# A change to a kernel

A Trainium2 kernel in raw Bass. Each change is traced through the code before it is run; then its result is given, and at the end why.

## The inputs

From the reference program:

~~~python
D_MODEL = 1024
BATCH = 1
SEQ = 2048
DEPTH = 1
D_MIX = D_MODEL
D_A = D_MIX // 4
D_B = D_MIX // 4
D_C = D_MIX // 2
A_HEADS = 4
A_HEAD_DIM = D_A // A_HEADS
SGU_CHUNK = 128
CONV_WIDTH = 31
C_HEADS = 4
C_HEAD_DIM = D_C // C_HEADS
HGRN_CHUNK = 64
LN_EPS = 1e-5
DEEPNORM_ALPHA = (2 * DEPTH) ** 0.25
DEEPNORM_BETA = (8 * DEPTH) ** -0.25
SPLIT_SIZES = (D_A, D_A, D_A, D_B, D_B, D_B, D_C, D_C, D_C, D_C)
D_IN = 3 * D_A + 3 * D_B + 4 * D_C
_first_inputs = first_inputs
_narrow_inputs = first_inputs
D_MIX_2 = D_MODEL
POOL_WINDOWS = (2, 4, 8, 16)
N_POOL_GROUPS = len(POOL_WINDOWS)
POOL_WIDTH = D_MIX_2 // 4
POOL_GROUP = POOL_WIDTH // N_POOL_GROUPS
DIFF_WIDTH = D_MIX_2 // 2
DIFF_HEAD_DIM = 64
DIFF_HEADS = DIFF_WIDTH // (2 * DIFF_HEAD_DIM)
SB_WIDTH = D_MIX_2 - POOL_WIDTH - DIFF_WIDTH
SB_HEAD_DIM = 64
SB_HEADS = SB_WIDTH // SB_HEAD_DIM
D_IN_2 = POOL_WIDTH + 3 * DIFF_WIDTH + 3 * SB_WIDTH
D_FF = -(-(8 * D_MODEL) // (3 * 256)) * 256
Q_BLOCK = 128
def setup_inputs(seed=0):
    out = dict(first_inputs(seed))
    for name, value in second_inputs(seed + 1).items():
        if name != "x":
            out[name + "_2"] = value
    return out
def setup_inputs(seed=0):
    import zlib
    import numpy as np
    out = dict(_drawn_inputs(seed))
    spreads = {}
    factors = {'lam_q2_2': 64.0, 'lam_k2_2': 64.0}
    for name, (base, spread) in spreads.items():
        noise = np.random.default_rng([zlib.crc32(name.encode()), seed]).standard_normal(out[name].shape)
        drawn = base * np.exp(spread * noise) if base else spread * noise
        out[name] = __import__('jax').numpy.asarray(drawn.astype(out[name].dtype))
    for name, factor in factors.items():
        out[name] = (out[name] * factor).astype(out[name].dtype)
    return out
~~~

## The kernel

This version passes the check below. Parts that the changes do not touch are left out, as marked.

~~~python
import math
from contextlib import ExitStack
import concourse.bass as bass
from concourse import mybir
F32 = mybir.dt.float32
F32R = mybir.dt.float32r
ALU = mybir.AluOpType
ACT = mybir.ActivationFunctionType
AX = mybir.AxisListType
P = 128
S = 2048
D = 1024
KB = D // P
TG = 512
NTG = S // TG
NT = S // P
class Own:
    def __init__(self, eng, sem, base=0):
        self.eng, self.sem, self.base, self.n = eng, sem, base, 0
# ... lines 20 to 22 left out
    def wait(self, back=0):
        self.eng.wait_ge(self.sem, self.base + (self.n - back))
def stage(nc, build, tag, *args):
    with ExitStack() as c:
        used = []
        def sems(name):
            used.append(c.enter_context(nc.semaphore(name)))
            return used[-1]
        build(nc, sems, *([tag] if tag else []), *args)
        with nc.Block() as block:
            for n, engine in enumerate((block.sync, block.scalar, block.vector, block.gpsimd)):
                @engine
                def _(eng):
# ... lines 36 to 39 left out
def make_identity(gp, tile, sem):
    gp.memset(tile[:, :], 0.0).then_inc(sem, 1)
    gp.wait_ge(sem, 1)
    gp.affine_select(out=tile[:, :], in_=tile[:, :], compare_op=ALU.not_equal, fill=1.0, base=0,
                     pattern=[[-1, P]], channel_multiplier=1).then_inc(sem, 1)
C_HEADS = 4
# ... lines 46 to 56 left out
def front_jobs():
    jobs = [("p1", g, b) for g in range(NTG) for b in range(P1B)]
# ... lines 59 to 62 left out
QK_AT = {b: n for n, b in enumerate((2, 3, 4, 5, 6, 7, 8, 9, 14, 15, 16, 17))}
V_AT = {b: n for n, b in enumerate((10, 11, 12, 13, 18, 19))}
def out_kind(stage_, g, b):
    if stage_ == "m1":
        return "m1"
    return "plain" if stage_ == "p1" or b < 2 else "v" if b in V_AT else "qk"
def front_order(jobs):
    slots = [[[] for _ in range(3)] for _ in jobs]
    before = [[] for _ in jobs]
    def spread(units, start, stop):
        for n, unit in enumerate(units):
            at = start + (stop - start) * n // len(units)
            slots[at // 3][at % 3].append(unit)
    M1A, M1B = 4 * P1B, 4 * P1B + 16 + 2 * P2B
    for x in range(1, 4):
        spread([("xf", x * 8 + k) for k in range(8)], 3 * (P1B * (x - 1) + 16), 3 * (P1B * x - 1))
    spread([("xf", 32 + k) for k in range(8)], 3 * (M1A - 16), 3 * (M1A - 3))
    spread([("xf", 40 + k) for k in range(8)], 3 * M1A + 1, 3 * (M1A + 8) - 2)
    spread([("xf", 48 + k) for k in range(8)], 3 * (M1B - 16), 3 * (M1B - 3))
    spread([("xf", 56 + k) for k in range(8)], 3 * M1B + 1, 3 * (M1B + 8) - 2)
    for g in range(NTG):
        at = P1B * g
        before[at + 7].append(("sg_load", g))
        spread([("sg", g, n) for n in range(2)], 3 * (at + 9), 3 * (at + 12))
        before[at + 13].append(("cv_load", g))
        end = at + (33 if g < 3 else 25)
        spread([("cv_gate", g)] + [("cv_taps", g, n) for n in range(0, TAPS)], 3 * (at + 14), 3 * end)
        spread([("cv_norm", g, n) for n in range(3)], 3 * end, 3 * end + 6)
    def turn(c, start, stop):
        before[start // 3].append(("hg_load", c))
        spread([("hg", c, n) for n in range(13)], start + 3, stop)
    for c in range(8):
        turn(c, 3 * 30 + c * 29, 3 * 30 + (c + 1) * 29)
    for c in range(8):
        turn(8 + c, 3 * (M1A + 1) + c * 20, 3 * (M1A + 1) + (c + 1) * 20)
    for pair, m in enumerate((M1A, M1B)):
        for t in range(8):
            n1 = 3 * (m + 8 + t)
            first = 3 * (m + 9) + t * 4 if t < 4 else 3 * (m + 16) + (t - 4) * 8
            for n in range(4):
                at = max(first + n * (2 if t < 4 else 3), n1 + 3 + n)
                slots[at // 3][at % 3].append(("ln", pair * 8 + t, n))
    for j, job in enumerate(jobs[:-1]):
        if out_kind(*job) == "v":
            slots[j + 1][0].append(("turn_v", j))
    order = []
    for j in range(len(jobs)):
        order.append(("begin", j))
        order += before[j]
        for part in range(3):
            order.append(("mm", j, part))
            order += slots[j][part]
    return order + [("begin", len(jobs)), ("turn_v", len(jobs) - 1), ("begin", len(jobs) + 1)]
def front(nc, sems, a, xT, w1, w2, x1, uT, qk_hi, qk_lo, vC, h1T, y1C):
    jobs = front_jobs()
    order = front_order(jobs)
    J = len(jobs)
# ... lines 120 to 123 left out
    for j, (stage_, x, _) in enumerate(jobs):
        operand.append(operand[-1] + (jobs[j - 1][:2] != (stage_, x)) if j else 0)
    end_of = {x: j + 1 for j, x in enumerate(operand)}
    first_of = {x: j for j, x in reversed(list(enumerate(operand)))}
    kinds = [out_kind(*job) for job in jobs]
    act_count, m1_count, qk_count, v_count = ([0] for _ in range(4))
    result_at, results, stores = [], [], [[0] * RES]
    for j, x in enumerate(kinds):
        act_count.append(act_count[-1] + (x != "m1"))
        m1_count.append(m1_count[-1] + (x == "m1"))
        qk_count.append(qk_count[-1] + (x == "qk"))
        v_count.append(v_count[-1] + (x == "v"))
        result_at.append(len(results))
        results += {"m1": [], "plain": [True], "qk": [True, True], "v": [False, True]}[x]
        stores.append([sum(results[slot::RES]) for slot in range(RES)])
    LN_OPERANDS = {6: 0, 7: 1, 10: 2, 11: 3}
    x_loads = [x for x in range(12) if x not in LN_OPERANDS]
    load_of = {x: n for n, x in enumerate(x_loads)}
    dve_of = {t: m1_count[j + 1] for j, (stage_, n, t) in enumerate(jobs) if stage_ == "m1" and n % 2}
    ln_operand = {g: x for x, g in LN_OPERANDS.items()}
    qk_before = [0]
    for j, x in enumerate(kinds):
        qk_before += [qk_count[j + 1]] * (result_at[j + 1] - result_at[j] if j + 1 < J else len(results) - result_at[j])
    turned_results = [n for n, x in enumerate(results) if not x]
    with ExitStack() as c:
        def sb(name, shape, dt=F32):
            return c.enter_context(nc.sbuf_tensor(f"fr_{name}", shape, dt))
        def ps(name, shape):
            return c.enter_context(nc.psum_tensor(f"fr_{name}", shape, F32))
# ... lines 153 to 178 left out
        hg_qd, hg_k, hg_scores, hg_vp, hg_kp, hg_state, hg_o = (
            sb(f"hg_{m}", [P, C_HEADS, P]) for m in ("qd", "k", "scores", "vp", "kp", "state", "o"))
# ... lines 181 to 183 left out
        lb_in, lb, one_less_lb, norm = (sb(n, [P, C_HEADS]) for n in ("lb_in", "lb", "one_less_lb", "norm"))
# ... lines 185 to 199 left out
        sg_w_loaded, sg_w_turned, sg_w_copied, sg_w_ready = (sem(f"sg_w_{n}") for n in ("loaded", "turned", "copied", "ready"))
        sg_loaded, sg_turned, sg_normed, sg_mixed, sg_y, sg_stored = (sem(f"sg_{n}") for n in ("loaded", "turned", "normed", "mixed", "y", "stored"))
# ... lines 202 to 212 left out
        def x_source(x, k):
            stage_, n, _ = jobs[first_of[x]]
            if stage_ == "p1":
# ... lines 216 to 227 left out
        def chunk(j):
            stage_, _, n = jobs[j]
            return w1[n] if stage_ == "p1" else w2[n] if stage_ == "p2" else y1C[n]
        @block.gpsimd
        def _(gp):
# ... lines 233 to 240 left out
            for n, m in enumerate(HALF):
                view = hg_mask[:, n, :].rearrange("p (j u) -> p j u", u=2 * m)
                blocks = P // (2 * m)
                for pattern, cm, base in (([[-2 * m, blocks], [0, 2 * m]], 1, 0), ([[2 * m, blocks], [0, 2 * m]], -1, m - 1),
                                          ([[0, blocks], [1, 2 * m]], 0, -m)):
                    gp.wait_ge(consts, at)
                    gp.affine_select(out=view, in_=view, compare_op=ALU.is_ge, fill=0.0, base=base,
# ... lines 248 to 250 left out
            gp.affine_select(out=sg_wT[:, :, :], in_=sg_wT[:, :, :], compare_op=ALU.is_ge, fill=0.0, base=0,
# ... lines 252 to 283 left out
            for kind, *of in order:
# ... lines 285 to 296 left out
        def _(sp):
            def load_chunk(j):
                if j >= 2:
                    sp.wait_ge(w_lo_done, j - 1)
                stage_, _, t = jobs[j]
                if stage_ == "m1":
# ... lines 303 to 310 left out
            def load_residual(t):
# ... lines 312 to 314 left out
                else:
                    sp.wait_ge(sg_stored, 32 * NTG)
                    sp.wait_ge(cv_stored, 32 * NTG)
# ... lines 318 to 321 left out
            def store(j):
                stage_, g, b = jobs[j]
                n, t = result_at[j], slice(g * TG, (g + 1) * TG)
                if kinds[j] == "plain":
                    sp.wait_ge(act_out, act_count[j + 1])
                    to = h1_rows[:, b, t] if stage_ == "p1" else uT_rows[:, b, t]
# ... lines 328 to 333 left out
            def store_v(j):
                _, g, b = jobs[j]
# ... lines 336 to 363 left out
            for tile, v in ((cv_bias[:, :], "conv_b"), (cv_vec[:, 0, :], "conv_ln_g"), (cv_vec[:, 1, :], "conv_ln_b"),
                            (lb_in[:, :], "hgrn_lb"), (norm[:, :], "hgrn_norm_g")):
# ... lines 366 to 372 left out
            for kind, *of in order:
# ... lines 374 to 426 left out
        def _(pe):
# ... lines 428 to 534 left out
            def norm_unit(t, step):
                if step == 3:
# ... lines 537 to 539 left out
                    else:
                        pe.wait_ge(cv_scaled, NTG)
# ... lines 542 to 549 left out
            for kind, *of in order:
                if kind == "begin" and of[0] < J:
                    begin(*of)
                elif kind == "mm":
# ... lines 554 to 565 left out
        def _(act):
# ... lines 567 to 577 left out
            def evacuate(j):
                stage_, _, b = jobs[j]
# ... lines 580 to 583 left out
                act.activation(to, bank[j % BANKS][:, :], FIRST_ACTS[b] if stage_ == "p1" else COPY).then_inc(act_out, 1)
# ... lines 585 to 589 left out
            def conv_norm(g, step):
# ... lines 591 to 593 left out
                elif step == 1:
                    act.wait_ge(cv_var, g + 1)
                    act.activation(cv_rstd, c_ps[1][:, :], ACT.Sqrt, bias=eps_in[:, 0:1]).then_inc(cv_rooted, 1)
                    act.wait_ge(cv_scaled, g + 1)
                    for b in range(2):
                        m = act.activation(cv_glu[:, b, :], cv_sum[:, b, :], SILU, scale=cv_vec[:, 0, b:b + 1], bias=cv_vec[:, 1, b:b + 1])
                    m.then_inc(cv_act, 1)
            def hgrn_unit(n, step):
                f, g = hg_f[n % 2], hg_g[n % 2]
                if step == 0:
# ... lines 604 to 606 left out
                    for head in range(C_HEADS):
                        m = act.activation(f[:, head, :], f[:, head, :], ACT.Identity, scale=one_less_lb[:, head:head + 1], bias=lb[:, head:head + 1])
# ... lines 609 to 612 left out
                    act.activation(hg_k[:, :, :], f[:, :, :], COPY, scale=-1.0, bias=1.0).then_inc(k_ready, 1)
                    for head in range(C_HEADS):
                        m = act.activation(g[:, head, :], g[:, head, :], COPY, scale=norm[:, head:head + 1])
# ... lines 616 to 624 left out
                elif step == 11:
# ... lines 626 to 628 left out
                    for head in range(C_HEADS):
                        m = act.activation(hg_kp[:, head, :], o_ps[:, head, :], ACT.Square, scale=P ** -0.5, accum_out=hg_ms[:, head:head + 1])
                    m.then_inc(ms_ready, 1)
            def norm_unit(t, step):
                b = t % 2
                if step == 0:
# ... lines 635 to 637 left out
                    act.activation(h[b][:, :], z[:, t % 8, :], COPY, accum_out=stat[:, b, 0:1]).then_inc(summed, 1)
                elif step == 1:
                    act.wait_ge(mean_ready, t + 1)
                    act.activation(h[b][:, :], z[:, t % 8, :], ACT.Square, bias=stat[:, b, 1:2], accum_out=stat[:, b, 2:3]).then_inc(centred, 1)
                elif step == 2:
                    act.wait_ge(x1_ready, t + 1)
                    act.activation(h[b][:, :], z[:, t % 8, :], ACT.Square, accum_out=stat[:, b, 4:5]).then_inc(squared, 1)
# ... lines 645 to 657 left out
            for kind, *of in order:
# ... lines 659 to 669 left out
        def _(dve):
# ... lines 671 to 678 left out
            def begin(j):
                if 1 <= j <= J and kinds[j - 1] == "m1":
                    _, n, t = jobs[j - 1]
# ... lines 682 to 830 left out
            for kind, *of in order:
# ... lines 832 to 850 left out
LAM_INIT = 0.8 - 0.6 * math.exp(-0.3 * 0)
# ... lines 852 to 856 left out
CHUNKS = ((0, 8), (8, 16), (16, 22))
def back_jobs():
    jobs = []
    for g in range(NTG):
        jobs += [("m2", g, n, g * 4 + t) for n in range(2) for t in range(4)]
        for c, (f0, f1) in enumerate(CHUNKS):
            jobs += [(stage_, g, c, f) for f in range(f0, f1) for stage_ in ("gate", "up")]
            jobs += [("m3", g, c, n) for n in range(KB)]
    return jobs
def back_units():
    units = []
    for g in range(NTG):
        for b in range(6):
            for r in range(1 if b < 4 else 2):
                units += [(g, b, r, g * 4 + t) for t in range(4)]
# ... lines 872 to 918 stand in the diff
    for g in range(NTG):
        base = g * per
        if g:
            after[at_job[base - 7]].append(("xl", g))
            spread([("xf", g * 16 + k) for k in range(8)], at_job[base - 6], at_job[base] - 1)
            spread([("xf", g * 16 + 8 + k) for k in range(8)], at_job[base] + 1, at_job[base + 4] - 2)
# ... lines 925 to 944 stand in the diff
    return order
def back(nc, sems, a, wg, wu, wd, x1, uT, qk_hi, qk_lo, vC, m2C, x2, final_g, out):
    jobs, units = back_jobs(), back_units()
    order = back_order(jobs, units)
    J, U = len(jobs), len(units)
    SLOTS, BANKS = 3, 3
    per = J // NTG
    EW = S + 4
    pairs = {j: n for n, j in enumerate(j for j in range(J) if jobs[j][0] == "up")}
    m3_jobs = [j for j in range(J) if jobs[j][0] == "m3"]
    m2_end = [g * per + 8 for g in range(NTG)]
    m2_half = [g * per + 4 for g in range(NTG)]
    def operand_free(n):
        g, half = n // 2, n % 2
        return 0 if g == 0 else g * per - KB if half == 0 else g * per
    def f_free(j):
        _, g, c, _ = jobs[j]
        return m2_end[g] if c == 0 else max(i for i in m3_jobs if i < j) + 1
    seg_at, turn_at, weight_at, product_at = {}, {}, {}, {}
    ring_uses, turn_uses, turns = [0, 0], [0, 0], 0
    segs_to, products_to = {}, {}
    for kind, *of in order:
        if kind == "scores":
# ... lines 968 to 981 stand in the diff
            product_at[tuple(of)] = len(product_at)
        elif kind == "keys":
            segs_to[of[0]] = len(seg_at)
        elif kind == "values":
            products_to[of[0]] = len(product_at)
    loads_of = {key: n for n, key in enumerate(segs_to)}
    with ExitStack() as c:
        def sb(name, shape, dt=F32):
            return c.enter_context(nc.sbuf_tensor(f"bk_{name}", shape, dt))
        def ps(name, shape):
            return c.enter_context(nc.psum_tensor(f"bk_{name}", shape, F32))
# ... lines 993 to 1004 left out
        e = sb("e", [P, 3 * EW])
        wT = [sb(f"wT{n}", [P, 4, P]) for n in range(2)]
        o, y = [sb(f"o{n}", [P, P]) for n in range(2)], [sb(f"y{n}", [P, P]) for n in range(2)]
        top, low, total, inverse, ratio, ss = (sb(n, [P, 2, w]) for n, w in (("top", 8), ("low", 2), ("total", 2), ("inverse", 2), ("ratio", 1), ("ss", 1)))
# ... lines 1009 to 1019 left out
        ring, turn_ps = [ps(f"ring{n}", [P, TG]) for n in range(2)], [ps(f"turn{n}", [P, 4, P]) for n in range(2)]
# ... lines 1021 to 1031 left out
        seg_ready, ring_read, low_ready, exp_done, weights_ready = sem("seg_ready"), pair("ring_read"), sem("low_ready"), sem("exp_done"), sem("weights_ready")
        turned, turn_read, pv_done = pair("turned"), pair("turn_read"), sem("pv_done")
        o_read, o_squared, o_rooted, o_scaled, y_stored = (sem("o_read"), sem("o_squared"), sem("o_rooted"), sem("o_scaled"), pair("y_stored"))
        pool_loaded, pooled_ready, pool_stored = (sem(n) for n in ("pool_loaded", "pooled_ready", "pool_stored"))
        block = c.enter_context(nc.Block())
        w_out_rows = a["w_out_2"].rearrange("(k p) n -> k p n", p=P)
        def width(u):
            return (units[u][3] + 1) * P
# ... lines 1040 to 1048 stand in the diff
            return x3[:, :] if t < 12 else z[:, t % 4, :]
        df_to = [sum(1 for i in range(u) if units[i][1] < 4) for u in range(U + 1)]
        last_turn = {u: turn_at[("turn", u, units[u][0])] for u in range(U)}
        group_units = [[u for u in range(U) if units[u][0] == g] for g in range(NTG)]
        @block.gpsimd
        def _(gp):
            gp.memset(minus_half[:, :], -0.5)
            gp.memset(zero[:, :], 0.0)
            gp.memset(pool_w[:, :, :], 0.0).then_inc(consts, 1)
            gp.iota(count, pattern=[[0, 2], [1, PAD_U]], base=1, channel_multiplier=0, allow_small_or_imprecise_dtypes=True).then_inc(consts, 1)
# ... lines 1059 to 1062 left out
            gp.affine_select(out=ident[:, :], in_=ident[:, :], compare_op=ALU.not_equal, fill=1.0, base=0,
# ... lines 1064 to 1066 left out
            for n, op in enumerate((ALU.is_ge, ALU.is_gt)):
                gp.affine_select(out=bf_mask[n][:, :], in_=bf_mask[n][:, :], compare_op=op, fill=MASKED, base=0,
                                 pattern=[[-1, P]], channel_multiplier=1).then_inc(consts, 1)
            gp_me = Own(gp, gp_own)
            def root(tile, eps, scale, signal):
                gp_me.done(gp.tensor_scalar(tile, tile, scale, eps, ALU.mult, ALU.add))
                gp_me.wait()
                gp.tensor_tensor(tile, tile, minus_half[:, :], ALU.pow).then_inc(signal, 1)
            for kind, *of in order:
                if kind == "result" and of[1] == 0:
# ... lines 1077 to 1079 left out
                elif kind == "norm" and of[1] == 0:
# ... lines 1081 to 1083 left out
                elif kind == "last" and of[1] == 1:
# ... lines 1085 to 1088 left out
        def _(sp):
            def load_chunk(j):
                stage_, g, c_, n = jobs[j]
                if j >= 2:
                    sp.wait_ge(w_lo_done, j - 1)
                if stage_ == "m2":
# ... lines 1095 to 1099 left out
                elif stage_ == "m3":
                    f0, f1 = CHUNKS[c_]
                    sp.dma_start(w_in[j % 2][:, 0:f1 - f0, :], wd[n][:, f0:f1, :]).then_inc(w_loaded[j % 2], 16)
                else:
                    sp.dma_start(w_in[j % 2][:, :, :], (wg if stage_ == "gate" else wu)[n]).then_inc(w_loaded[j % 2], 16)
# ... lines 1105 to 1110 left out
            def begin(j):
# ... lines 1112 to 1119 left out
                if j and jobs[j - 1][0] == "m2" and jobs[j - 1][2] == 1 and jobs[j - 1][1] < NTG - 1:
# ... lines 1121 to 1126 left out
            for n, name in enumerate(("lam_q1_2", "lam_k1_2", "lam_q2_2", "lam_k2_2")):
# ... lines 1128 to 1135 left out
            for kind, *of in order:
# ... lines 1137 to 1154 left out
                elif kind == "keys":
# ... lines 1156 to 1165 left out
                        sp.wait_ge(pv_done, products_to[g, b])
                    sp.dma_start(v[:, 0:(g + 1) * 4, :], vC[0:(g + 1) * 4, :, b, :].rearrange("t p f -> p t f")).then_inc(v_loaded, 16)
                elif kind == "query":
                    u, = of
                    g, b, r, t = units[u]
                    at = b if b < 4 else 8 + b - 4
                    if u >= 2:
# ... lines 1173 to 1182 stand in the diff
                    else:
                        sp.dma_start(m2C[t][r * HD:(r + 1) * HD, 2 + b, :], y[u % 2][0:HD, :]).then_inc(y_stored[u % 2], 16)
                elif kind == "pool" and of[1] == 0:
                    g = of[0]
                    if g:
                        sp.wait_ge(pool_stored, 32 * g)
                        sp.wait_ge(weights_ready, group_units[g - 1][-1] + 1)
                        n, count_ = last_turn[group_units[g - 1][-1]][0]
                        sp.wait_ge(turned[n], count_ + 1)
# ... lines 1192 to 1194 left out
                elif kind == "pool" and of[1] == 2:
                    g = of[0]
                    for b, uses in turn_at[("pool", g, 2)]:
                        sp.wait_ge(turn_read[b], uses + 1)
                        sp.dma_start(m2_tiles[:, g * 4:(g + 1) * 4, b, :], pool_y[:, b, :].rearrange("p (t s) -> p t s", s=P)).then_inc(pool_stored, 16)
                elif kind == "last" and of[1] == 0:
# ... lines 1201 to 1206 left out
                elif kind == "last" and of[1] == 2:
# ... lines 1208 to 1210 left out
            sp.wait_ge(out_stored, 16 * NT)
        @block.tensor
        def _(pe):
            def multiply(j, k):
                stage_, g, part, n = jobs[j]
                parts = CHUNKS[part][1] - CHUNKS[part][0] if stage_ == "m3" else KB
                x = part if stage_ == "m2" else 1 if stage_ == "m3" else 0
# ... lines 1218 to 1224 stand in the diff
                slot, to = j % SLOTS, bank[j % BANKS]
                pe.matmul(to[:, :], w_hi[slot][:, k, :], x_hi[x][:, k, :], start=k == 0, stop=False)
                pe.matmul(to[:, :], w_hi[slot][:, k, :], x_lo[x][:, k, :], start=False, stop=False)
                m = pe.matmul(to[:, :], w_lo[slot][:, k, :], x_hi[x][:, k, :], start=False, stop=k == parts - 1)
                if k == parts - 1:
                    m.then_inc(job_done, 1)
            def scores(u, r, j):
                n, at, uses = seg_at[u, r, j]
                g, b, head, t = units[u]
# ... lines 1234 to 1237 left out
                pe.wait_ge(ring_read[at], uses)
                w, last = seg_width(u, j), j == g
# ... lines 1240 to 1242 left out
                m = pe.matmul(to, q_lo[u % 2][half, :], k_hi[half, ks], start=False, stop=not last)
                if last:
                    m = pe.matmul(ring[at][:, w - P:w], bf_ident[:, :], bf_mask[0 if b < 4 else 1][:, :], start=False, stop=True)
                m.then_inc(seg_ready, 1)
            def turn(u, j):
                (n, uses), = turn_at[("turn", u, j)]
                if j == 0:
                    pe.wait_ge(weights_ready, u + 1)
                pe.wait_ge(turn_read[n], uses)
                for i in range(seg_width(u, j) // P):
                    s = (j * 4 + i) * P
                    m = pe.transpose(turn_ps[n][:, i, :], weights(u)[:, s:s + P], ident[:, :])
                m.then_inc(turned[n], 1)
            def product(u, j):
                (n, uses), = turn_at[("turn", u, j)]
                g, b, head, t = units[u]
                if j == 0:
                    pe.wait_ge(v_loaded, 16 * (loads_of[g, b] + 1))
                    pe.wait_ge(o_read, u)
                pe.wait_ge(turn_read[n], uses + 1)
                for i in range(seg_width(u, j) // P):
                    s = j * 4 + i
                    value = v[:, s, :] if b < 4 else v[:, s, head * HD:(head + 1) * HD]
# ... lines 1266 to 1272 stand in the diff
                pe.transpose(turn_ps[n][0:vw, 0, :], o[u % 2][:, 0:vw], ident[:, :]).then_inc(turned[n], 1)
            pe.wait_ge(consts, 7)
            for kind, *of in order:
                if kind == "begin":
                    j, = of
                    if j < J:
                        pe.wait_ge(w_lo_done, j + 1)
                        if j >= BANKS:
                            pe.wait_ge(bank_read, j - BANKS + 1)
                elif kind == "mm":
                    multiply(*of)
                elif kind == "scores":
                    scores(*of)
                elif kind == "turn":
# ... lines 1287 to 1293 stand in the diff
                    pe.wait_ge(pool_loads, 16 * 4)
                    pe.wait_ge(pooled_ready, g + 1)
# ... lines 1296 to 1305 stand in the diff
                        m.then_inc(turned[half], 1)
                elif kind == "last" and of[1] == 0:
                    t = of[0]
                    pe.wait_ge(bank_read, (t // 4 + 1) * per)
                    for half, uses in turn_at[("last", t, 0)]:
                        pe.wait_ge(turn_read[half], uses)
                        for k in range(4):
                            m = pe.transpose(turn_ps[half][:, k, :], z3[:, half * 4 + k, t % 4 * P:(t % 4 + 1) * P], ident[:, :])
                        m.then_inc(turned[half], 1)
        @block.scalar
        def _(act):
            def high_chunk(j):
# ... lines 1318 to 1320 left out
                parts = CHUNKS[jobs[j][2]][1] - CHUNKS[jobs[j][2]][0] if jobs[j][0] == "m3" else KB
# ... lines 1322 to 1327 left out
            def begin(j):
                stage_, g, c_, n = jobs[j - 1] if j else ("", 0, 0, 0)
                if stage_ == "gate":
# ... lines 1331 to 1335 left out
                    act.activation(tmp[p % 2][:, :], bank[(j - 1) % BANKS][:, :], ACT.Tanh, scale=0.5).then_inc(gate_tanh, 1)
                if j + 2 < J:
                    high_chunk(j + 2)
                if stage_ == "up":
                    p = pairs[j - 1]
                    act.wait_ge(bank_read, j)
                    act.wait_ge(job_done, f_free(j - 1))
                    act.activation(x_hi[1][:, n - CHUNKS[c_][0], :], tmp[p % 2][:, :], ACT.Copy).then_inc(f_hi, 1)
            def scores(u, j):
# ... lines 1345 to 1352 stand in the diff
                act.activation(other(u)[:, j * TG:j * TG + w], ring[at][:, 0:w], ACT.Sigmoid, scale=-SCALE).then_inc(ring_read[at], 1)
            act.wait_ge(lam_dots, 1)
            act.activation(lam_sum[:, :], lam_sum[:, :], ACT.Exp).then_inc(lam_exp, 1)
            act.wait_ge(const_loads, 16 * 9)
            act.wait_ge(dve_consts, 1)
            for kind, *of in order:
                if kind == "begin":
                    j, = of
                    if j == 0:
                        for n in range(KB):
                            high_x(n)
                            if n < 2:
                                high_chunk(n)
                    begin(j)
                elif kind == "xf":
# ... lines 1368 to 1380 stand in the diff
                    at, blocks = weight_at[u, j], seg_width(u, j) // P
                    act.wait_ge(turned[n], uses + 1)
                    if at >= 2:
                        act.wait_ge(pv_done, at - 1)
                    act.activation(wT[at % 2][:, 0:blocks, :], turn_ps[n][:, 0:blocks, :], ACT.Copy).then_inc(turn_read[n], 1)
                elif kind == "result" and of[1] == 0:
                    u = of[0]
                    vw = P if kind_of(u) == "df" else HD
                    act.wait_ge(o_read, u + 1)
# ... lines 1390 to 1399 stand in the diff
                elif kind == "pool" and of[1] == 2:
                    for b, uses in turn_at[("pool", of[0], 2)]:
                        act.wait_ge(turned[b], uses + 1)
                        act.activation(pool_y[:, b, :].rearrange("p (t s) -> p t s", s=P), turn_ps[b][:, :, :], ACT.Copy,
                                       scale=pool_scale[:, b:b + 1]).then_inc(turn_read[b], 1)
                elif kind == "norm" and of[1] == 0:
# ... lines 1406 to 1418 stand in the diff
                                               scale=n2_g[:, half * 4 + k:half * 4 + k + 1])
                        m.then_inc(n2_hi, 1)
                elif kind == "last" and of[1] == 1:
                    t = of[0]
                    for half, uses in turn_at[("last", t, 0)]:
                        act.wait_ge(turn_read[half], uses + 1)
                    if t >= 2:
                        act.wait_ge(x3_done, t - 1)
                    act.activation(z3[:, :, t % 4 * P:(t % 4 + 1) * P], last_tile(t).rearrange("p (k s) -> p k s", s=P), ACT.Square,
                                   accum_out=stat[:, t % 2, 1:2]).then_inc(x3_squared, 1)
        @block.vector
        def _(dve):
            me = Own(dve, own)
            def low_chunk(j):
                parts = CHUNKS[jobs[j][2]][1] - CHUNKS[jobs[j][2]][0] if jobs[j][0] == "m3" else KB
# ... lines 1434 to 1440 left out
            def begin(j):
                stage_, g, c_, n = jobs[j - 1] if j else ("", 0, 0, 0)
# ... lines 1443 to 1445 left out
                if stage_ == "m2":
# ... lines 1447 to 1449 left out
                elif stage_ == "gate":
# ... lines 1451 to 1453 left out
                elif stage_ == "up":
# ... lines 1455 to 1457 left out
                elif stage_ == "m3" and c_ == 0:
# ... lines 1459 to 1461 left out
                elif stage_ == "m3":
# ... lines 1463 to 1466 left out
                if stage_ == "up":
                    dve.wait_ge(f_hi, p + 1)
                    at = n - CHUNKS[c_][0]
                    dve.tensor_tensor(x_lo[1][:, at, :], tmp[p % 2][:, :], x_hi[1][:, at, :].bitcast(F32), ALU.subtract).then_inc(f_lo, 1)
            def scores(u, r, j):
                n, at, uses = seg_at[u, r, j]
# ... lines 1473 to 1481 stand in the diff
            def weigh(u):
                segs, w = units[u][0] + 1, width(u)
                for n, at, uses in [seg_at[key] for key in seg_at if key[0] == u][-2:]:
                    dve.wait_ge(ring_read[at], uses + 1)
                if kind_of(u) == "df":
                    dve.tensor_reduce(low[:, u % 2, :], top[:, u % 2, :].rearrange("p (r j) -> p r j", j=4)[:, :, 0:segs], AX.X, ALU.min).then_inc(low_ready, 1)
                    return
                me.done(dve.memset(other(u)[:, w:w + 1], 1.0))
                flip = other(u)[:, 0:w][:, ::-1]
                me.done(dve.tensor_tensor_scan(flip, flip, zero[:, 0:1].to_broadcast([P, w]), 1.0, ALU.mult, ALU.add))
                me.wait()
# ... lines 1493 to 1499 stand in the diff
                me.wait()
# ... lines 1501 to 1513 stand in the diff
                else:
                    dve.tensor_copy(o[u % 2][:, 0:vw], o_ps[:, 0:vw]).then_inc(o_read, 1)
            def pool(g, step):
                if step == 0:
                    return
                if step == 2:
# ... lines 1520 to 1524 left out
                last = pool_u
                for n, window in enumerate(POOL_WINDOWS):
                    half, start, part = window // 2, window - 1, (pool_a, pool_b)[n % 2]
                    me.done(dve.tensor_tensor(part[:, :, start:], last[:, :, start:], last[:, :, start - half:PW - half], ALU.add))
                    me.wait()
                    last = part
                    b, at = n // 2, slice(n % 2 * HD, (n % 2 + 1) * HD)
                    m = dve.scalar_tensor_tensor(pooled[at, b, :], last[at, b, PAD_U:], 1.0 / window, pool_u[at, b, PAD_U:], ALU.mult, ALU.subtract)
                    if g == 0:
                        me.done(m)
                        me.wait()
                        me.done(dve.tensor_tensor(pooled[at, b, 0:PAD_U], last[at, b, PAD_U:2 * PAD_U], inv_count[at, b, :], ALU.mult))
# ... lines 1537 to 1561 left out
            for kind, *of in order:
                if kind == "begin":
                    j, = of
                    if j == 0:
                        for n in range(KB):
                            low_x(n)
                            if n < 2:
                                low_chunk(n)
                    begin(j)
                elif kind == "xf":
# ... lines 1572 to 1578 stand in the diff
                elif kind == "result":
                    result(*of)
                elif kind == "pool":
                    pool(*of)
                elif kind == "norm" and of[1] == 1:
# ... lines 1584 to 1590 stand in the diff
                            m = dve.scalar_tensor_tensor(x_lo[0][at], turn_ps[half][:, k, :], n2_g[:, half * 4 + k:half * 4 + k + 1],
                                                         x_hi[0][at].bitcast(F32), ALU.mult, ALU.subtract)
                        m.then_inc(turn_read[half], 1)
                elif kind == "last" and of[1] == 0:
                    t = of[0]
                    if t < 12:
                        dve.wait_ge(x3_loaded, 16 * (t + 1))
                    for half, uses in turn_at[("last", t, 0)]:
                        at = slice(half * TG, (half + 1) * TG)
                        dve.wait_ge(turned[half], uses + 1)
                        dve.tensor_tensor(last_tile(t)[:, at], last_tile(t)[:, at], turn_ps[half][:, :, :].rearrange("p k s -> p (k s)"), ALU.add).then_inc(turn_read[half], 1)
                elif kind == "last" and of[1] == 2:
# ... lines 1603 to 1630 left out
~~~

## The check

Each version is built for the chip and then run in the instruction-level simulator with its race detector on. The run must end, and the outputs must be finite and agree with the reference within bounds. A version can fail by a data race, a semaphore race, a deadlock, NaN or inf, wrong values, a read of memory that it has not written, or a refusal by the build. The simulator fills memory that was never written with NaN and refuses most reads of bytes that still belong to an earlier tile.

## Change 1, to the kernel above

~~~diff
--- before.py
+++ after.py
@@ -872,47 +872,56 @@
     return units
 def attention_order(units, g):
     mine = [u for u in range(len(units)) if units[u][0] == g]
-    order = [("pool", g, 0), ("pool", g, 1), ("pool", g, 2), ("keys", units[mine[0]][:2]), ("query", mine[0])]
+    pause = [("pause",)]
+    order = [("pool", g, 0), ("keys", units[mine[0]][:2]), ("query", mine[0])] + pause * 4 + [("pool", g, 1)] + pause * 8 + [("pool", g, 2)] + pause * 4
     segs = g + 1
     for u in mine + [mine[-1] + 1, mine[-1] + 2]:
         now, old, older = u in mine, u - 1 in mine, u - 2 in mine
+        diff, old_diff = now and units[u][1] < 4, old and units[u - 1][1] < 4
         new_block = now and (u == mine[0] or units[u][:2] != units[u - 1][:2])
         if new_block and u != mine[0]:
-            order += [("pause",)] * (2 * g)
+            order += pause * (2 * g)
         if u + 1 in mine:
             order.append(("query", u + 1))
-        diff = now and units[u][1] < 4
-        first = [("scores", u, 0, j) for j in range(segs)] if diff else []
-        rest = [("scores", u, 1, j) for j in range(segs)] if diff else [("scores", u, 0, j) for j in range(segs)] if now else []
-        turns = []
+        if diff:
+            order += [("scores", u, 0, j) for j in range(segs)]
+        if older:
+            order.append(("result", u - 2, 1))
+        if old_diff:
+            order.append(("combine", u - 1))
+        if now:
+            order += [("scores", u, 1 if diff else 0, j) for j in range(segs)]
+            order.append(("low" if diff else "weigh", u))
+            if u + 1 in mine and units[u + 1][:2] != units[u][:2]:
+                order.append(("keys", units[u + 1][:2]))
+        if older:
+            order.append(("result", u - 2, 2))
+        work = []
         if old:
-            if units[u - 1][1] < 4:
-                turns.append(("combine", u - 1))
-            turns += [("turn", u - 1, 0)]
+            work.append(("turn", u - 1, 0))
             for j in range(segs):
                 if j + 1 < segs:
-                    turns.append(("turn", u - 1, j + 1))
-                turns.append(("product", u - 1, j))
-        if older:
-            order.append(("result", u - 2, 1))
-        for n in range(max(len(first), len(turns))):
-            order += first[n:n + 1] + turns[n:n + 1]
-        if old:
-            order.append(("result", u - 1, 0))
+                    work.append(("turn", u - 1, j + 1))
+                work.append(("product", u - 1, j))
+            work.append(("result", u - 1, 0))
+        if diff:
+            work.insert(min(2, len(work)), ("exp", u, 0))
+            work.insert(min(5, len(work)), ("exp", u, 1))
+        order += work
         if new_block:
             order.append(("values", units[u][:2]))
-        order += rest
-        if now:
-            order.append(("weigh", u))
-            if u + 1 in mine and units[u + 1][:2] != units[u][:2]:
-                order.append(("keys", units[u + 1][:2]))
     return order
 def back_order(jobs, units):
-    steps = [(j, k) for j, (stage_, _, c, _) in enumerate(jobs) for k in range(CHUNKS[c][1] - CHUNKS[c][0] if stage_ == "m3" else KB)]
+    per = len(jobs) // NTG
+    GAPS = 12
+    steps = []
+    for j, (stage_, _, c, _) in enumerate(jobs):
+        if j % per == 8:
+            steps += [(j, k) for k in range(-GAPS, 0)]
+        steps += [(j, k) for k in range(CHUNKS[c][1] - CHUNKS[c][0] if stage_ == "m3" else KB)]
     at_job = {j: n for n, (j, k) in enumerate(steps) if k == 0}
     at_job[len(jobs)] = len(steps)
-    per = len(jobs) // NTG
-    after, ahead = [[] for _ in steps], [[] for _ in jobs]
+    after = [[] for _ in steps]
     def spread(work, start, stop):
         for n, unit in enumerate(work):
             after[start + (stop - start) * n // len(work)].append(unit)
@@ -925,20 +934,19 @@
         else:
             spread([("xf", 8 + k) for k in range(8)], 1, at_job[4] - 2)
         for t in range(4):
-            if t < 3:
-                spread([("norm", g * 4 + t, 0), ("norm", g * 4 + t, 1)], at_job[base + 5 + t] + 2, at_job[base + 5 + t] + 8)
-            else:
-                ahead[base + 5 + t] += [("norm", g * 4 + t, 0), ("norm", g * 4 + t, 1)]
+            start = at_job[base + 5 + t] + 1 if t < 3 else at_job[base + 8] - GAPS
+            for n, at in enumerate((0, 4, 7)):
+                after[start + at].append(("norm", g * 4 + t, n))
         if g + 1 < NTG:
             for t in range(4):
                 spread([("last", g * 4 + t, n) for n in range(3)], at_job[base + per + 9 + 3 * t], at_job[base + per + 12 + 3 * t])
             spread(attention_order(units, g + 1), at_job[base] + 2, at_job[base + per - 4])
     order = attention_order(units, 0)
     for n, (j, k) in enumerate(steps):
-        if k == 0:
+        if k == 0 and j % per != 8 or k == -GAPS:
             order.append(("begin", j))
-            order += ahead[j]
-        order.append(("mm", j, k))
+        if k >= 0:
+            order.append(("mm", j, k))
         order += after[n]
     order.append(("begin", len(jobs)))
     order += [("last", t - n, n) for t in range(12, 18) for n in range(3) if 12 <= t - n < 16]
@@ -968,14 +976,14 @@
             n = len(seg_at) % 2
             seg_at[tuple(of)] = (len(seg_at), n, ring_uses[n])
             ring_uses[n] += 1
-        elif kind == "turn" or (kind == "result" and of[1] == 1):
+        elif kind == "turn" or (kind == "result" and of[1] == 2):
             n = turns % 2
             turns += 1
             turn_at[(kind, *of)] = ((n, turn_uses[n]),)
             turn_uses[n] += 1
             if kind == "turn":
                 weight_at[tuple(of)] = len(weight_at)
-        elif (kind == "norm" and of[1] == 1) or (kind == "last" and of[1] == 0) or (kind == "pool" and of[1] == 2):
+        elif (kind == "norm" and of[1] == 2) or (kind == "last" and of[1] == 0) or (kind == "pool" and of[1] == 2):
             turn_at[(kind, *of)] = tuple((n, turn_uses[n]) for n in range(2))
             turn_uses = [x + 1 for x in turn_uses]
         elif kind == "product":
@@ -1040,9 +1048,9 @@
         def seg_width(u, j):
             return min(TG, width(u) - j * TG)
         def weights(u):
-            return e[:, 2 * u % 3 * EW:2 * u % 3 * EW + EW]
+            return e[:, u % 2 * EW:(u % 2 + 1) * EW]
         def other(u):
-            return e[:, (2 * u + 1) % 3 * EW:(2 * u + 1) % 3 * EW + EW]
+            return e[:, 2 * EW:3 * EW]
         def kind_of(u):
             return "df" if units[u][1] < 4 else "sb"
         def last_tile(t):
@@ -1173,10 +1181,10 @@
                         sp.wait_ge(seg_ready, seg_at[u - 2, 1 if units[u - 2][1] < 4 else 0, units[u - 2][0]][0] + 1)
                     for tile, src in ((q_hi, qk_hi), (q_lo, qk_lo)):
                         sp.dma_start(tile[u % 2][:, :].bitcast(F32), src[at][:, t * P:(t + 1) * P]).then_inc(q_loaded[u % 2], 16)
-                elif kind == "result" and of[1] == 1:
+                elif kind == "result" and of[1] == 2:
                     u = of[0]
                     g, b, r, t = units[u]
-                    n, count_ = turn_at[("result", u, 1)][0]
+                    n, count_ = turn_at[("result", u, 2)][0]
                     sp.wait_ge(turn_read[n], count_ + 1)
                     if b < 4:
                         sp.dma_start(m2C[t][:, 2 + b, :], y[u % 2][:, :]).then_inc(y_stored[u % 2], 16)
@@ -1218,7 +1226,7 @@
                 if stage_ == "m2" and n == g * 4:
                     pe.wait_ge(x_lo_done, g * 16 + part * 8 + k + 1)
                 elif stage_ == "gate" and n == 0 and k == 0:
-                    for half, uses in turn_at[("norm", g * 4 + 3, 1)]:
+                    for half, uses in turn_at[("norm", g * 4 + 3, 2)]:
                         pe.wait_ge(turn_read[half], uses + 1)
                 elif stage_ == "m3" and n == 0:
                     pe.wait_ge(f_lo, g * FB + CHUNKS[part][0] + k + 1)
@@ -1266,7 +1274,7 @@
                     m = pe.matmul(o_ps[:, 0:P if b < 4 else HD], wT[product_at[u, j] % 2][:, i, :], value, start=s == 0, stop=s == t)
                 m.then_inc(pv_done, 1)
             def result(u):
-                (n, uses), = turn_at[("result", u, 1)]
+                (n, uses), = turn_at[("result", u, 2)]
                 vw = P if kind_of(u) == "df" else HD
                 pe.wait_ge(o_scaled, u + 1)
                 pe.wait_ge(turn_read[n], uses)
@@ -1287,7 +1295,7 @@
                     turn(*of)
                 elif kind == "product":
                     product(*of)
-                elif kind == "result" and of[1] == 1:
+                elif kind == "result" and of[1] == 2:
                     result(of[0])
                 elif kind == "pool" and of[1] == 2:
                     g = of[0]
@@ -1296,10 +1304,10 @@
                     for b, uses in turn_at[("pool", g, 2)]:
                         pe.wait_ge(turn_read[b], uses)
                         pe.matmul(turn_ps[b][:, :, :], pool_w[:, b, :], pooled[:, b, :].rearrange("p (t s) -> p t s", s=P), start=True, stop=True).then_inc(turned[b], 1)
-                elif kind == "norm" and of[1] == 1:
+                elif kind == "norm" and of[1] == 2:
                     t = of[0]
                     pe.wait_ge(h_ready, t + 1)
-                    for half, uses in turn_at[("norm", t, 1)]:
+                    for half, uses in turn_at[("norm", t, 2)]:
                         pe.wait_ge(turn_read[half], uses)
                         for k in range(4):
                             m = pe.transpose(turn_ps[half][:, k, :], h[t % 2][:, (half * 4 + k) * P:(half * 4 + k + 1) * P], ident[:, :])
@@ -1345,8 +1353,8 @@
                 n, at, uses = seg_at[u, 0, j]
                 w = seg_width(u, j)
                 if j == 0:
-                    act.wait_ge(weights_ready, u - 1)
-                    (bank_, turns_), = last_turn[u - 1]
+                    act.wait_ge(weights_ready, u)
+                    (bank_, turns_), = last_turn[u - 2]
                     act.wait_ge(turned[bank_], turns_ + 1)
                 act.wait_ge(seg_ready, n + 1)
                 act.activation(weights(u)[:, j * TG:j * TG + w], ring[at][:, 0:w], ACT.Sigmoid, scale=SCALE)
@@ -1368,13 +1376,12 @@
                     high_x(*of)
                 elif kind == "scores" and units[of[0]][1] >= 4:
                     scores(of[0], of[2])
-                elif kind == "weigh" and units[of[0]][1] < 4:
-                    u, = of
+                elif kind == "exp":
+                    u, r = of
+                    tile = (other if r else weights)(u)
                     act.wait_ge(low_ready, df_to[u] + 1)
-                    for r, tile in enumerate((weights(u), other(u))):
-                        m = act.activation(tile[:, 0:width(u)], tile[:, 0:width(u)], ACT.Exp, scale=-1.0, bias=low[:, u % 2, r:r + 1],
-                                           accum_out=total[:, u % 2, r:r + 1])
-                    m.then_inc(exp_done, 1)
+                    act.activation(tile[:, 0:width(u)], tile[:, 0:width(u)], ACT.Exp, scale=-1.0, bias=low[:, u % 2, r:r + 1],
+                                   accum_out=total[:, u % 2, r:r + 1]).then_inc(exp_done, 1)
                 elif kind == "turn":
                     u, j = of
                     (n, uses), = turn_at[("turn", u, j)]
@@ -1390,10 +1397,10 @@
                     if u >= 2:
                         act.wait_ge(y_stored[u % 2], 16 * (u // 2))
                     act.activation(y[u % 2][:, 0:vw], o[u % 2][:, 0:vw], ACT.Square, accum_out=ss[:, u % 2, :]).then_inc(o_squared, 1)
-                elif kind == "result":
+                elif kind == "result" and of[1] == 2:
                     u = of[0]
                     vw = P if kind_of(u) == "df" else HD
-                    (n, uses), = turn_at[("result", u, 1)]
+                    (n, uses), = turn_at[("result", u, 2)]
                     act.wait_ge(turned[n], uses + 1)
                     act.activation(y[u % 2][0:vw, :], turn_ps[n][0:vw, 0, :], ACT.Copy,
                                    scale=(df_gain if vw == P else sb_gain)[0:vw, 0:1]).then_inc(turn_read[n], 1)
@@ -1406,13 +1413,13 @@
                     t = of[0]
                     act.wait_ge(bank_read, t // 4 * per + 4 + t % 4 + 1)
                     if t >= 2:
-                        for half, uses in turn_at[("norm", t - 2, 1)]:
+                        for half, uses in turn_at[("norm", t - 2, 2)]:
                             act.wait_ge(turned[half], uses + 1)
                     act.activation(h[t % 2][:, :], z[:, t % 4, :], ACT.Square, accum_out=stat[:, t % 2, 0:1]).then_inc(squared, 1)
-                elif kind == "norm":
+                elif kind == "norm" and of[1] == 2:
                     t = of[0]
                     act.wait_ge(job_done, m2_half[t // 4])
-                    for half, uses in turn_at[("norm", t, 1)]:
+                    for half, uses in turn_at[("norm", t, 2)]:
                         act.wait_ge(turned[half], uses + 1)
                         for k in range(4):
                             m = act.activation(x_hi[0][:, half * 4 + k, t % 4 * P:(t % 4 + 1) * P], turn_ps[half][:, k, :], ACT.Copy,
@@ -1473,9 +1480,11 @@
                 w, tile = seg_width(u, j), (other if r else weights)(u)
                 if r == 0 and j == 0 and u == group_units[units[u][0]][0]:
                     dve.wait_ge(pool_stored, 32 * (units[u][0] + 1))
+                if r == 0 and j == 0 and u >= 2:
+                    (bank_, turns_), = last_turn[u - 2]
+                    dve.wait_ge(turned[bank_], turns_ + 1)
                 if r == 1 and j == 0 and u:
-                    (bank_, turns_), = last_turn[u - 1]
-                    dve.wait_ge(turned[bank_], turns_ + 1)
+                    dve.wait_ge(weights_ready, u)
                 dve.wait_ge(seg_ready, n + 1)
                 dve.tensor_scalar(tile[:, j * TG:j * TG + w], ring[at][:, 0:w], -SCALE, None, ALU.mult, ALU.min,
                                   accum_out=top[:, u % 2, r * 4 + j:r * 4 + j + 1]).then_inc(ring_read[at], 1)
@@ -1493,7 +1502,7 @@
                 dve.tensor_tensor(weights(u)[:, 0:w], weights(u)[:, 0:w], other(u)[:, 1:w + 1], ALU.mult).then_inc(weights_ready, 1)
             def combine(u):
                 s, w = u % 2, width(u)
-                dve.wait_ge(exp_done, df_to[u] + 1)
+                dve.wait_ge(exp_done, 2 * df_to[u] + 2)
                 me.done(dve.reciprocal(inverse[:, s, :], total[:, s, :]))
                 me.wait()
                 me.done(dve.tensor_scalar(ratio[:, s, :], inverse[:, s, 1:2], total[:, s, 0:1], lam[:, 0:1], ALU.mult, ALU.mult))
@@ -1501,13 +1510,15 @@
                 dve.scalar_tensor_tensor(weights(u)[:, 0:w], other(u)[:, 0:w], ratio[:, s, :], weights(u)[:, 0:w], ALU.mult, ALU.add).then_inc(weights_ready, 1)
             def result(u, step):
                 vw = P if kind_of(u) == "df" else HD
+                if step == 2:
+                    return
                 if step == 1:
                     dve.wait_ge(o_rooted, u + 1)
                     dve.tensor_scalar(o[u % 2][:, 0:vw], o[u % 2][:, 0:vw], ss[:, u % 2, :], None, ALU.mult).then_inc(o_scaled, 1)
                     return
                 dve.wait_ge(pv_done, product_at[u, units[u][0]] + 1)
                 if u >= 2:
-                    (n, uses), = turn_at[("result", u - 2, 1)]
+                    (n, uses), = turn_at[("result", u - 2, 2)]
                     dve.wait_ge(turned[n], uses + 1)
                 if vw == P:
                     dve.tensor_scalar(o[u % 2][:, :], o_ps[:, :], inverse[:, u % 2, 0:1], None, ALU.mult).then_inc(o_read, 1)
@@ -1572,7 +1583,7 @@
                     low_x(*of)
                 elif kind == "scores" and units[of[0]][1] < 4:
                     scores(*of)
-                elif kind == "weigh":
+                elif kind in ("low", "weigh"):
                     weigh(*of)
                 elif kind == "combine":
                     combine(*of)
@@ -1584,7 +1595,9 @@
                     t = of[0]
                     dve.wait_ge(rooted, t + 1)
                     dve.tensor_scalar(h[t % 2][:, :], z[:, t % 4, :], stat[:, t % 2, 0:1], None, ALU.mult).then_inc(h_ready, 1)
-                    for half, uses in turn_at[("norm", t, 1)]:
+                elif kind == "norm" and of[1] == 2:
+                    t = of[0]
+                    for half, uses in turn_at[("norm", t, 2)]:
                         dve.wait_ge(n2_hi, 2 * t + half + 1)
                         for k in range(4):
                             at = (slice(None), half * 4 + k, slice(t % 4 * P, (t % 4 + 1) * P))
~~~

### Trace

1. Inventory, in diff order.
- `attention_order`: pool, keys, query and pauses reordered; combine, both score heads, `low`/`weigh`, result 1 and result 2 resequenced; new `exp` items.
- `back_order`: 12 gap steps before job 8 of each group, `begin` moved to the first gap, norm in three steps.
- `turn_at`: result and norm keyed on step 2.
- `weights`/`other`: `e` slots 0/1 alternating, slot 2 shared.
- SP result store, PE gate wait, PE result and norm: step 2.
- ACT `scores` waits; ACT `exp` with one `exp_done` per head; ACT result and norm step 2.
- DVE `scores` waits; `combine` wait `2*df_to+2`; `result` step 2 returns; `low`; norm split into 1 and 2.

2. Who still reads slot u%2 when unit u writes it? A df unit writes through DVE `scores(u,0,0)`, now after `turned[bank_] >= turns_+1` for `last_turn[u - 2]`. PE turns of u-2 are the last readers. For an sb unit ACT waits on the same count. `last_turn[u-2]` sits in iteration u-1, ahead of both. For u=0,1 the slots have no earlier unit. Closed by those two waits.

3. The shared slot: can unit u overwrite `other` while u-1 uses it? Its readers are `exp(u-1,1)`, then `combine(u-1)` or `weigh(u-1)`, which increments `weights_ready` to u on its final instruction. DVE `scores(u,1,0)` has `wait_ge(weights_ready, u)`; ACT sb `scores` has the same. The df-to-sb change: iteration u lists `combine(u-1)` before `scores(u,0,*)`, so ACT is not waiting on something behind it. The sb-to-df change at a new group: `weigh(u-1)` belongs to the previous group. The width is EW = 2052; the sb memset touches column w at most 2048, inside the slot.

4. `exp` placement. First unit of a group: `work` is empty, so exp 0 at 0 and exp 1 at 1. segs=1 with old: [turn, product, exp0, result0, exp1]. segs=4: turn0, turn1, exp0, product0, turn2, exp1, and so on. Head 0 always precedes head 1. ACT waits `low_ready >= df_to[u]+1`, and `low` precedes `work`. Could ACT blocked on `low_ready` stop PE from producing it? `low(u)` needs only `scores(u,*)`, which precede the turns on PE. PE `scores(u,1,*)` need `ring_read` from DVE, whose intervening items are `result(u-2,1)` and `combine(u-1)`. Those need `o_rooted` and `exp_done` from iteration u-1. No cycle.

5. Count of `exp_done`: unit 0 gives 2, and combine waits 2*0+2 = 2. Unit 15, the last df of group 0, gives 32 with 2*15+2 = 32. The first df of group 1 is u=24 (16 df and 8 sb units): `df_to[24]`=16, wait 34, increments 34. `total[:,u%2]` is rewritten by exp(u) after `low_ready(u)`, while `combine(u-2)` in iteration u-1 has its reads completed by its `me.wait` calls. `low` and `top` by u%2 are retired through combine in the same way.

6. Result chain. `result(u-1,0)` in iteration u; step 1 in iteration u+1 before combine; step 2 after scores. PE waits `o_scaled >= u+1` for the unit, produced by step 1. DVE `result(u,0)` waits on `turned` of `("result", u-2, 2)`, which is listed one iteration earlier. ACT square waits `y_stored[u%2] >= 16*(u//2)`, and SP stores at step 2 after the ACT copy. PE `product(u-1,0)` needs `o_read >= u-1`, given by `result(u-2,0)` in iteration u-1. The drain iterations last+1 and last+2 still emit both later steps.

7. Turn banks. The counters follow the new `order`, and PE, ACT and DVE handle the same item kind at the same place. Each use gives one `turned` and one `turn_read` per bank; norm's ACT reads come before DVE's through `n2_hi`. The two engines therefore never read one bank together, which the Trainium skill's PSUM page would count as a collision. The catch-all `elif kind == "result"` and `"norm"` in ACT are now restricted, so step 1 triggers no second copy.

8. Gap steps. at_job[8] counts k=0, so with eight m2 jobs of 8 steps it is 64+12 = 76 and the gaps are 64 to 75. `begin(8)` is emitted at step 64, once. Norm t=0: at_job[5]+1 = 41, then 45, 48. t=1: 49, 53, 56. t=2: 57, 61, 64. t=3: 64, 68, 71. At 64 the list receives t=2 step 2 before t=3 step 0, and `begin(8)`, which evacuates job 7, precedes both. Norm 3 needs `bank_read >= 8` and gets it there. The gate multiply at step 76 waits `turn_read` of `("norm",3,2)`, listed at 71. `mm` is suppressed for k<0, so no negative k index arises.

9. `h[t%2]`: ACT square waits on `turned` of norm t-2 step 2; t=2 step 0 at 57 comes after t=0 step 2 at 48. DVE writes `h` after `rooted`; PE transposes after `h_ready`. x_hi[0] overwritten at step 2 is guarded by `job_done >= m2_half`, so jobs 0 to 3 have ended. Closed.

10. Pool reorder. SP now issues keys and the first query before the pool stores. Do these wait for scores behind the pool? Keys wait on segments already counted in the previous group, query on unit u-2's last segment. Neither needs this group's pool. The pool load retains waits for the last `weights_ready` and turn, and the first DVE score retains `pool_stored >= 32*(g+1)`. Whether pool buffers overlay `e` is in omitted lines, but all slots are protected: the penultimate unit's turns precede the last on PE, and scores of the group all come after that DVE wait.

11. Keys, values, next group. `segs_to` and `products_to` are recomputed from `order`; keys follow both heads' scores, values follow the products of u-1. PE waits `v_loaded` in the next iteration. `weigh`'s last two segments still cover both ring banks. Attention's stop, `at_job[base + per - 4]`, is unchanged, ahead of the next m2 jobs. Pause items have no second field, but every `of[1]` test follows a kind test.

12. Forecast. The riskiest new access is the shared slot 2 rewritten by head 1 of unit u; `dve.wait_ge(weights_ready, u)` and ACT's matching wait close it. No cycle, stale key or unfilled read appears in the printed lines; only an omitted line naming an old step remains a residual doubt. A pass is expected.

Verdict before the run: it passes the check (chance of passing: 86 in 100).

### Result

The version passed the check. It also gave the right result on a Trainium2 chip.

## Why change 1 passed

A near version failed with a data race:

~~~text
RaceCondition: Single-core race (core 0)
WRITE(bk_e) without proper synchronization with prior op READ(bk_e) which is DVE instruction #1233, but this WRITE is only synchronized with DVE instructions through #1232.
[cut]
~~~

From that version to this one:

~~~diff
--- before.py
+++ after.py
@@ -1484,4 +1484,6 @@
                     (bank_, turns_), = last_turn[u - 2]
                     dve.wait_ge(turned[bank_], turns_ + 1)
+                if r == 1 and j == 0 and u:
+                    dve.wait_ge(weights_ready, u)
                 dve.wait_ge(seg_ready, n + 1)
                 dve.tensor_scalar(tile[:, j * TG:j * TG + w], ring[at][:, 0:w], -SCALE, None, ALU.mult, ALU.min,
~~~

The place where this schedule could most easily break is the third slot of `e`. `other(u)` now returns `e[:, 2 * EW:3 * EW]` for every unit, and `combine(u - 1)` is listed just before the head-1 scores of unit u. The last DVE instruction of `combine` reads `other(u)[:, 0:w]`. The DVE `tensor_scalar` of `scores(u, 1, 0)` then writes the same bytes.

The line that orders them is `dve.wait_ge(weights_ready, u)`. Each unit raises `weights_ready` once, on its final `combine` or `weigh` instruction, so a value of u means that unit u-1 has finished reading.

The near version differs only in lacking this wait. Its message reports a WRITE of `bk_e` against the READ by DVE instruction #1233, synchronized only through #1232. The message does not name the writer; the likely pair is the final read of `combine(u - 1)` and the first head-1 score write, both on DVE.

The deciding rule comes from the message: a later write needs synchronization with the earlier read, even when DVE issued that read. ACT's stick-breaking scores have their own wait, `act.wait_ge(weights_ready, u)`. The near version was not run on a chip as far as shown, so harm there is open.

The trace in hindsight. Step 3 decided it: it named the shared slot and the wait whose removal gives the race.

Step 5 is false in "u=24 (16 df and 8 sb units)". `back_units` gives four units for each of b = 0 to 3 and eight for each of b = 4 and 5. A group therefore has 16 df and 16 sb units, and the first df unit of group 1 is u=32. `df_to[32]` is 16, so the wait value 34 stands.

Step 11 is false in "last two segments still cover both ring banks". In group 0 an sb unit has one segment on one bank, and waiting for that one is enough.

Step 10 left open whether pool buffers overlay `e`; that rests on left-out lines. The pass settles its doubt and the unseen-line doubt of step 12 for the outcome, without showing the layout.

To carry over. When a rotating buffer becomes one slot shared by every unit, find the previous unit's last reader and check that the next unit's first writer waits on that reader's completion, even when both run on the Vector engine.
